# A change to a kernel

A Trainium2 kernel in Tile for eight cores. Each change is traced through the code before it is run; then its result is given, and at the end why.

## The inputs

From the reference program:

~~~python
D_MODEL = 1024
BATCH = 1
SEQ = 256
DEPTH = 1
MEM_LEN = 256
MOBA_HEADS = 8
MOBA_HEAD_DIM = 64
MOBA_BLOCK = 256
MOBA_TOPK = 3
MOBA_Q_CHUNK = 32
RET_HEADS = 4
RET_QK_DIM = 128
RET_V_DIM = 128
RET_CHUNK = 128
ROPE_BASE = 10000.0
MEM_HEADS = 4
MEM_HEAD_DIM = 128
REL_BUCKETS = 32
REL_MAX_DIST = 2048
D_FF = 2816
CONV_WIDTH = 3
EPS = 1e-6
NEG_INF = -1e30
MOBA_W = MOBA_HEADS * MOBA_HEAD_DIM
RET_QK_W = RET_HEADS * RET_QK_DIM
RET_V_W = RET_HEADS * RET_V_DIM
MEM_W = MEM_HEADS * MEM_HEAD_DIM
IN_SIZES = (MOBA_W, MOBA_W, MOBA_W, RET_QK_W, RET_QK_W, RET_V_W, RET_V_W, MEM_W, D_MODEL, D_MODEL, D_MODEL)
IN_SPLIT_AT = tuple(int(s) for s in np.cumsum(IN_SIZES)[:-1])
D_IN = int(sum(IN_SIZES))
kernel_name = "hybrid_moba_retention_memory_block"
_drawn_inputs = setup_float32
def setup_float32(seed: int = 0) -> dict:
    key = jax.random.key(0)
    ks = jax.random.split(key, 18)
    f32 = jnp.float32
    L = DEPTH
    def dense(k, shape, fan_in):
        return jax.random.normal(k, shape, f32) * fan_in ** -0.5
    def gain(k, shape):
        return 1.0 + 0.02 * jax.random.normal(k, shape, f32)
    return {
        "x": jax.random.normal(ks[0], (BATCH, SEQ, D_MODEL), f32),
        "mem": jax.random.normal(ks[1], (BATCH, MEM_LEN, D_MODEL), f32),
        "g_mix": gain(ks[2], (L, D_MODEL)),
        "w_in": dense(ks[3], (L, D_MODEL, D_IN), D_MODEL),
        "rel_bias": 0.5 * jax.random.normal(ks[4], (REL_BUCKETS, MOBA_HEADS), f32),
        "ret_gn_gain": gain(ks[5], (L, RET_V_W)),
        "g_mem": gain(ks[6], (L, D_MODEL)),
        "w_mem_kv": dense(ks[7], (L, D_MODEL, 2 * MEM_W), D_MODEL),
        "w_br_attn": dense(ks[8], (L, MOBA_W, D_MODEL), MOBA_W),
        "w_br_ret": dense(ks[9], (L, RET_V_W, D_MODEL), RET_V_W),
        "w_br_mem": dense(ks[10], (L, MEM_W, D_MODEL), MEM_W),
        "w_out": dense(ks[11], (L, D_MODEL, D_MODEL), D_MODEL),
        "g_ffn": gain(ks[12], (L, D_MODEL)),
        "w_up": dense(ks[13], (L, D_MODEL, 2 * D_FF), D_MODEL),
        "conv_w": dense(ks[14], (L, CONV_WIDTH, 2 * D_FF), CONV_WIDTH),
        "conv_b": 0.02 * jax.random.normal(ks[15], (L, 2 * D_FF), f32),
        "w_down": dense(ks[16], (L, D_FF, D_MODEL), D_FF),
        "g_final": gain(ks[17], (D_MODEL,)),
    }
def setup_float32(seed=0):
    import zlib
    import numpy as np
    out = dict(_drawn_inputs(seed))
    spreads = {}
    factors = {'g_mix': 3.677,
     'ret_gn_gain': 7.899,
     'g_mem': 8.0,
     'g_ffn': 13.132,
     'conv_b': 12.597,
     'g_final': 8.229,
     'rel_bias': 2.822}
    for name, (base, spread) in spreads.items():
        noise = np.random.default_rng([zlib.crc32(name.encode()), seed]).standard_normal(out[name].shape)
        drawn = base * np.exp(spread * noise) if base else spread * noise
        out[name] = jnp.asarray(drawn.astype(out[name].dtype))
    for name, factor in factors.items():
        out[name] = (out[name] * factor).astype(out[name].dtype)
    return out
def setup_inputs():
    return {k: jnp.asarray(v).astype(jnp.bfloat16) for k, v in setup_float32(0).items()}
~~~

## The kernel

This version passes the check below. Parts that the changes do not touch are left out, as marked.

~~~python
import math
import numpy as np
import ml_dtypes
import concourse.bass as bass
from concourse import mybir
from concourse.libnrt import PhysicalAddress, get_dma_mask_from_physical, logical_to_physical_core_id
BF = mybir.dt.bfloat16
F32 = mybir.dt.float32
F32R = mybir.dt.float32r
U16 = mybir.dt.uint16
AF = mybir.ActivationFunctionType
OP = mybir.AluOpType
AX = mybir.AxisListType
EPS = 1e-6
GROUP = [list(range(8))]
def input_shard_spec():
    r8 = ("core_a", "core_b", "hbm")
    pair8 = ("core_b", "hbm", "core_a")
    return {
        "rel_bias": (None, r8),
        "w_br_attn": (None, None, pair8),
        "w_br_ret": (None, None, pair8),
        "w_br_mem": (None, None, pair8),
        "w_out": (None, None, r8),
        "g_ffn": (None, r8),
        "w_down": (None, None, r8),
        "g_final": (r8,),
    }
def _bf(a):
    return np.ascontiguousarray(np.asarray(a, np.float32).astype(ml_dtypes.bfloat16))
# ... lines 31 to 56 left out
def kernel(tc, ins, outs):
# ... lines 58 to 63 left out
    SYNC = mybir.DependencyInfo(mybir.DependencyClass.Sync, mybir.DependencyReason.DATA)
    def after(one, first):
        tc.add_manual_dep(one.ins, first.ins.name, SYNC)
    w_in = ins["w_in"][0]
    w_kv = ins["w_mem_kv"][0]
    from contextlib import ExitStack
    with ExitStack() as st:
        st.enter_context(tc.manual_schedule())
        cp = st.enter_context(tc.sbuf_pool(name="cp", bufs=1))
        wk = st.enter_context(tc.sbuf_pool(name="wk", bufs=2))
        pst = st.enter_context(tc.psum_pool(name="pst", bufs=2))
        psm = st.enter_context(tc.psum_pool(name="psm", bufs=5))
        psz = st.enter_context(tc.psum_pool(name="psz", bufs=1))
        def T(shape, dt, name, pool=cp):
            return pool.tile(shape, dt, name=name)
        def PT(name):
            return pst.tile([128, 1024], BF, name=name, tag="tp")
        def PM(name):
            return psm.tile([128, 512], F32, name=name, tag="mm")
        HALF = [slice(0, 128), slice(128, 256)]
# ... lines 84 to 89 left out
        gm = T([128, 2, 8], BF, "gm")
        nc.sync.dma_start(out=x_sb[0][:], in_=ins["x"][0, 0:128, :])
        nc.scalar.dma_start(out=x_sb[1][:], in_=ins["x"][0, 128:256, :])
        warm = T([128, 512], BF, "warm")
        nc.vector.memset(warm[:], 0.0)
# ... lines 95 to 97 left out
        nc.scalar.activation(hot[:], warm[:, 0:1], AF.Exp)
        nc.gpsimd.dma_start(out=relx[0:32, :], in_=ins["rel_bias"][:, :])
        nc.gpsimd.dma_start(out=oneh[:], in_=onehot_d[:])
        nc.gpsimd.dma_start(out=gm[:, 0, :], in_=ins["g_mix"][0].rearrange("(p k) -> p k", k=8))
        for half, step, base in ((ident, -1, 0), (flip, 1, -127)):
            nc.gpsimd.affine_select(
                out=half, in_=half, compare_op=OP.not_equal, fill=1.0, base=base, pattern=[[step, 128]], channel_multiplier=1
            )
        def keep_warm(n):
            wps = PM("wps")
            while n > 0:
                w = min(n, 4) * 128
                nc.tensor.matmul(wps[:, 0:w], lhsT=warm[:, 0:128], rhs=warm[:, 0:w], start=True, stop=True)
                n -= 4
        pid = nc.partition_id()
        keep_warm(14)
        is_ret = pid < 4
        role = pid // 4
        head = pid % 4
        def wload(dst, src, cond=None):
            kw = {} if cond is None else dict(cond=cond)
            return nc.sync.dma_start(out=dst, in_=src, **kw)
        def pk(w):
            return w.rearrange("(p k) c -> p k c", k=8)
        wa = T([128, 8, 3, 64], BF, "wa")
        for s in range(2):
            wload(wa[:, :, s, :], pk(w_in[:, bass.ds(pid * 64 + 512 * s, 64)]))
        m_sb = [T([128, 1024], BF, f"m{m}") for m in range(2)]
        for m in range(2):
            wload(m_sb[m][:], ins["mem"][0, HALF[m], :], role)
        wload(gm[:, 1, :], ins["g_mem"][0].rearrange("(p k) -> p k", k=8), role)
        wq = T([128, 8, 128], BF, "wq")
        wload(wq[:], pk(w_in[:, bass.ds(pid * 128 + role * 1536 + 1536, 128)]))
        rot = T([128, 512], BF, "rot")
        wload(rot[0:64, :], rot_d[:], is_ret)
        wkr = T([128, 8, 128], BF, "wkr")
        wvr = T([128, 8, 128], BF, "wvr")
        wgr = T([128, 8, 128], BF, "wgr")
        wkm = T([128, 8, 128], BF, "wkm")
        wvm = T([128, 8, 128], BF, "wvm")
        dec = T([128, 256], BF, "dec")
        wload(wkr[:], pk(w_in[:, bass.ds(head * 128 + 2048, 128)]), is_ret)
        km_load = wload(wkm[:], pk(w_kv[:, bass.ds(head * 128, 128)]), role)
        wload(wvr[:], pk(w_in[:, bass.ds(head * 128 + 2560, 128)]), is_ret)
        wload(wvm[:], pk(w_kv[:, bass.ds(head * 128 + 512, 128)]), role)
        wload(dec[:], dec_d[bass.ds(head, 1), :, :].rearrange("o p f -> (o p) f"), is_ret)
        wload(wgr[:], pk(w_in[:, bass.ds(head * 128 + 3072, 128)]), is_ret)
        wload(wa[:, :, 2, :], pk(w_in[:, bass.ds(pid * 64 + 1024, 64)]))
        wz = T([128, 4, 3, 256], BF, "wz")
        for b in range(3):
            wload(wz[:, :, b, :], pk(w_in[:, bass.ds(head * 256 + 4096 + 1024 * b, 256)])[:, bass.ds(role * 4, 4), :])
        wba = T([128, 4, 128], BF, "wba")
        wload(wba[:], ins["w_br_attn"][0].rearrange("(p h) c -> p h c", h=4))
        wbr = T([128, 8, 128], BF, "wbr")
        wload(wbr[0:64, :, :], ins["w_br_ret"][0].rearrange("(p h) c -> p h c", h=8))
        wload(wbr[64:128, :, :], ins["w_br_mem"][0].rearrange("(p h) c -> p h c", h=8))
        wu = T([128, 8, 704], BF, "wu")
        def uload(s, k0, n):
            dst, col, w = (slice(0, 352), 0, 352) if s == 0 else (slice(384, 704), 2816, 320)
            return wload(
                wu[:, k0 : k0 + n, dst],
                ins["w_up"][0][k0 * 128 : (k0 + n) * 128, bass.ds(pid * 352 + col, w)].rearrange("(k p) c -> p k c", p=128),
            )
        def uload_rest():
            return wload(wu[:, :, 352:384], ins["w_up"][0][:, bass.ds(pid * 352 + 2816 + 320, 32)].rearrange("(k p) c -> p k c", p=128))
        ya_all = [T([128, 4, 128], BF, f"ya_all{m}") for m in range(2)]
        yr_all = [T([128, 8, 128], BF, f"yr_all{m}") for m in range(2)]
        mg_all = [T([128, 8, 128], BF, f"mg_all{m}") for m in range(2)]
        h_all = T([128, 2, 8, 128], BF, "h_all")
        ss_all = [T([128, 128], BF, f"ss_all{m}") for m in range(2)]
        a_all = [[T([128, n, 128], BF, f"a_all{m}{i}") for i, n in enumerate((8, 8, 6))] for m in range(2)]
        f_all = [T([128, 8, 132], U16, f"f_all{m}") for m in range(2)]
        z_got = [T([128, 256], BF, f"z_got{b}") for b in range(3)]
        cc = st.enter_context(
            tc.collective(
                replica_groups=GROUP,
                shared_outs=[t[:] for t in (*ya_all, *yr_all, *mg_all, h_all, *(t[0:32, :] for t in ss_all), *a_all[0], *a_all[1], *f_all, *z_got)],
                sems=21,
            )
        )
        sems = list(cc.sems)
        def send(dst, src, pat, **sizes):
            s = sems.pop(0)
            inc = cc.remote_dma_broadcast_einops(dst, src, remote_sem=s, repeat=pat, sizes=sizes or None)
            return (s, inc, dst), cc.last_trigger
        def recv(h):
            cc.wait_inc(h[0], h[1], acquire=[h[2]])
        for t in ss_all:
            nc.vector.memset(t[32:64, :], 0.0)
            nc.vector.memset(t[64:128, :], 0.0)
# ... lines 188 to 201 left out
        ident32 = T([128, 128], F32, "ident32")
        nc.gpsimd.tensor_copy(ident32[:], ident)
        def rsqrt_cols(dst, src):
            nc.gpsimd.tensor_scalar(dst, src, EPS, None, OP.add)
            nc.gpsimd.tensor_tensor(dst, dst, mhalf[:, 0 : src.shape[1]], OP.pow)
        def row_diag(col, nm):
            dg = T([128, 128], F32R, nm)
            nc.vector.tensor_scalar(dg[:], ident32[:], col, None, OP.mult)
            return dg
        def square(src, m, ss):
            junk = wk.tile([128, 1024], BF, name="junk")
            nc.scalar.activation(junk[:], src[m][:], AF.Square, scale=1.0 / 32.0, accum_out=ss[:, m : m + 1])
        def transpose_tiles():
            return [PT("tp"), PT("tp")] + [psm.tile([128, 1024], BF, name="tq", tag="mm") for _ in range(2)]
        def transposed(tps, src, m):
            for q in range(4):
                for k2 in range(2):
                    nc.tensor.transpose(
                        tps[q][:, k2 * 256 + m * 128 : k2 * 256 + m * 128 + 128],
                        src[m][:].rearrange("t (p k) -> t k p", k=8)[:, q * 2 + k2, :],
                        ident,
                    )
        def gained(dstT, tps, gi, k, on_act=False):
            src = tps[k // 2][:, (k % 2) * 256 : (k % 2) * 256 + 256]
            if on_act:
                nc.scalar.activation(dstT[:, k, :], src, AF.Copy, scale=gm32[:, gi, k : k + 1])
            else:
                nc.vector.tensor_scalar(dstT[:, k, :], src, gm32[:, gi, k : k + 1], None, OP.mult)
        def row_scale(rps, dg, rbc):
            for m in range(2):
                nc.tensor.matmul(rps[:, HALF[m]], lhsT=onesq[:], rhs=dg[m][:], start=True, stop=True)
            nc.scalar.activation(rbc[:], rps[:, 0:256], AF.Copy)
        def proj_T(ps, w, xt):
            for k in range(8):
                nc.tensor.matmul(ps, lhsT=w(k), rhs=xt[:, k, :], start=(k == 0), stop=(k == 7))
        def proj_N(ps, w, xt, m):
            for k in range(8):
                nc.tensor.matmul(ps, lhsT=xt[:, k, HALF[m]], rhs=w(k), start=(k == 0), stop=(k == 7))
# ... lines 240 to 245 left out
        transposed(xtp, x_sb, 0)
        bps = PM("bps")
        nc.tensor.matmul(bps[0:1, 0:384], lhsT=relx[:], rhs=oneh[:], start=True, stop=True)
        brow = T([1, 384], BF, "brow")
        brow_done = nc.scalar.activation(brow[:], bps[0:1, 0:384], AF.Copy)
        transposed(xtp, x_sb, 1)
        rsqrt_cols(xrs[:], xss[:])
        toep = T([128, 256], BF, "toep")
        b0 = brow[:]
        nc.gpsimd.dma_start(out=toep[:], in_=bass.AP(tensor=b0.tensor, offset=b0.offset, ap=[list(b0.ap[0]), [1, 128], [1, 256]]))
        after(km_load, brow_done)
        for k in (4, 0, 1, 2, 3):
            gained(xT, xtp, 0, k)
        for k in (6, 7, 5):
            gained(xT, xtp, 0, k, True)
        keep_warm(8)
        xdg = [row_diag(xrs[:, m : m + 1], f"xdg{m}") for m in range(2)]
        xbc = T([128, 256], F32, "xbc")
        qT = T([64, 256], BF, "qT")
        kT = T([64, 256], BF, "kT")
        def moba_qk_proj(split=True):
            qk = PM("qk")
            for j, k in enumerate((4, 6, 0, 7, 1, 2, 5, 3)):
                nc.tensor.matmul(qk[:, 0:256], lhsT=wa[:, k, 0:2, :], rhs=xT[:, k, :], start=(j == 0), stop=(j == 7))
                if split and j == 5:
                    row_scale(PM("xrp"), xdg, xbc)
            return qk
        def moba_qk_evac(qk):
            nc.vector.scalar_tensor_tensor(qT[:], qk[0:64, 0:256], 0.125, xbc[0:64, :], OP.mult, OP.mult)
            nc.vector.tensor_tensor(kT[:], qk[64:128, 0:256], xbc[64:128, :], OP.mult)
        va = T([128, 2, 64], BF, "va")
        pn = T([128, 384], BF, "pn")
        pT = T([128, 384], BF, "pT")
        yaT = T([64, 256], BF, "yaT")
        yT = [T([128, 128], BF, f"yT{m}") for m in range(2)]
        qT2 = T([128, 512], BF, "qT2")
        vr = T([128, 2, 128], BF, "vr")
        tz = T([128, 3, 256], BF, "tz")
        gn = T([128, 1], BF, "gn")
        cw = T([9, 352], BF, "cw")
        def small_loads():
            nc.gpsimd.dma_start(out=cw[8:9, 0:128], in_=ins["g_ffn"][0].rearrange("(o c) -> o c", o=1))
            cwv = ins["conv_w"][0].rearrange("r (s c) -> s r c", s=2)
            for s in range(2):
                nc.gpsimd.dma_start(out=cw[s * 3 : s * 3 + 3, :], in_=cwv[s, :, bass.ds(pid * 352, 352)])
            nc.gpsimd.dma_start(out=cw[6:8, :], in_=ins["conv_b"].rearrange("o (s c) -> (o s) c", s=2)[:, bass.ds(pid * 352, 352)])
        def moba_v():
            vps = PM("vps")
            for m in range(2):
                proj_N(vps[:, m * 64 : m * 64 + 64], lambda k: wa[:, k, 2, :], xT, m)
            return vps
        def moba_vcopy(vps):
            for m in range(2):
                nc.scalar.activation(va[:, m, :], vps[:, m * 64 : m * 64 + 64], AF.Copy, scale=xrs[:, m : m + 1])
        def moba_s(m):
            s = PM("s")
            n = 128 * (m + 1)
            nc.tensor.matmul(s[:, 0:n], lhsT=qT[:, HALF[m]], rhs=kT[:, 0:n], start=True, stop=False)
            nc.tensor.matmul(s[:, 0:128], lhsT=toep[:, HALF[m]], rhs=flip, start=False, stop=(m == 0))
            if m == 1:
                nc.tensor.matmul(s[:, 128:256], lhsT=toep[:, 0:128], rhs=flip, start=False, stop=True)
            return s
        def softmax_a(ps, n, scale, nm):
            mx = T([128, 1], F32, nm + "mx")
            nc.vector.reduce_max(mx[:], ps, axis=AX.X, negate=True)
            if scale is not None:
                nc.vector.tensor_scalar(mx[:], mx[:], scale, None, OP.mult)
            sm = T([128, 1], F32, nm + "sm")
            p = T([128, n], BF, nm + "p")
            nc.scalar.activation(p[:], ps, AF.Exp, bias=mx[:], scale=1.0 if scale is None else scale, accum_out=sm[:])
            return p, sm
        def softmax_b(p, sm, dst):
            nc.vector.reciprocal(sm[:], sm[:])
            nc.vector.tensor_scalar(dst, p[:], sm[:], None, OP.mult)
        def moba_pT(fill=None):
            tpa = PT("tpa")
            for b in range(3):
                nc.tensor.transpose(tpa[:, b * 128 : b * 128 + 128], pn[:, b * 128 : b * 128 + 128], ident)
                if b == 0 and fill is not None:
                    fill()
            nc.scalar.activation(pT[:], tpa[:, 0:384], AF.Copy)
        def moba_y():
            yps = PM("yps")
            nc.tensor.matmul(yps[0:64, 0:256], lhsT=va[:, 0, :], rhs=pT[:, 0:256], start=True, stop=False)
            nc.tensor.matmul(yps[0:64, 128:256], lhsT=va[:, 1, :], rhs=pT[:, 256:384], start=False, stop=True)
            nc.scalar.activation(yaT[:], yps[0:64, 0:256], AF.Copy)
        zown = [psz.tile([128, 512], F32, name="zown0", tag="zz")]
        z_put = [T([128, 256], BF, f"z_put{b}") for b in range(3)]
        wzo = T([128, 3, 4, 128], BF, "wzo")
        xo = T([128, 4, 128], BF, "xo")
        def z_pair(zp, b, side):
            c = slice(128 - side * 128, 256 - side * 128)
            for k in range(4):
                nc.tensor.matmul(zp, lhsT=wz[:, k, b, c], rhs=xT[:, side * 4 + k, :], start=(k == 0), stop=(k == 3))
        def z_mine(side, b):
            c = slice(side * 128, side * 128 + 128)
            for k in range(4):
                nc.tensor.matmul(
                    zown[0][:, b * 128 : b * 128 + 128], lhsT=wz[:, k, b, c], rhs=xT[:, side * 4 + k, 0:128], start=(b == 0 and k == 0), stop=False
                )
        def z_keep(side):
            nc.gpsimd.tensor_copy(xo[:], xT[:, side * 4 : side * 4 + 4, 128:256])
            for b in range(3):
                nc.gpsimd.tensor_copy(wzo[:, b], wz[:, :, b, side * 128 : side * 128 + 128])
        def z_late():
            zown.append(PM("zown1"))
            for b in range(3):
                for k in range(4):
                    nc.tensor.matmul(zown[1][:, b * 128 : b * 128 + 128], lhsT=wzo[:, b, k, :], rhs=xo[:, k, :], start=(b == 0 and k == 0), stop=False)
        def z_join(m):
            for b in range(3):
                nc.tensor.matmul(zown[m][:, b * 128 : b * 128 + 128], lhsT=ident, rhs=z_got[b][:, HALF[m]], start=False, stop=(b == 2))
        def z_gate(m):
            zs = wk.tile([128, 3, 128], F32, name="zs")
            nc.vector.tensor_tensor(
                zs[:],
                zown[m][:, 0:384].rearrange("p (b f) -> p b f", b=3),
                xbc[:, HALF[m]].rearrange("p (o f) -> p o f", o=1).to_broadcast([128, 3, 128]),
                OP.mult,
            )
            nc.scalar.activation(tz[:, :, HALF[m]], zs[:], AF.Tanh, scale=0.5)
        guard = tc.If(is_ret)
        with guard as arm:
            xh = T([128, 2], F32, "xh")
            nc.gpsimd.tensor_scalar(xh[:], xrs[:], 0.5, None, OP.mult)
            x2 = T([128, 2], F32, "x2")
            nc.gpsimd.tensor_tensor(x2[:], xrs[:], xrs[:], OP.mult)
            xe = T([128, 2], F32, "xe")
            nc.gpsimd.tensor_scalar(xe[:], xss[:], EPS, EPS, OP.add, OP.mult)
            nc.gpsimd.dma_start(out=gn[:], in_=ins["ret_gn_gain"][0][bass.ds(head * 128, 128)].rearrange("(p o) -> p o", o=1))
            moba_qk_evac(moba_qk_proj())
            nc.scalar.activation(rot[64:128, 0:256], rot[0:64, 0:256], AF.Copy)
            nc.scalar.activation(rot[64:128, 256:512], rot[0:64, 256:512], AF.Copy, scale=-1.0)
            t1 = T([128, 512], F32, "t1")
            t2 = T([128, 512], F32, "t2")
            def rotary_a(ps, e):
                c = slice(e * 256, e * 256 + 256)
                p = ps[:, 0:256]
                nc.vector.tensor_tensor(t1[:, c], p, rot[:, 0:256], OP.mult)
                nc.vector.tensor_tensor(t2[0:64, c], p[64:128, :], rot[64:128, 256:512], OP.mult)
                nc.vector.tensor_tensor(t2[64:128, c], p[0:64, :], rot[0:64, 256:512], OP.mult)
            def rotary_b(e, eng):
                c = slice(e * 256, e * 256 + 256)
                eng.tensor_tensor(qT2[:, c], t1[:, c], t2[:, c], OP.add)
            rq = PM("rq")
            proj_T(rq[:, 0:256], lambda k: wq[:, k, :], xT)
            rotary_a(rq, 0)
            rotary_b(0, nc.gpsimd)
            small_loads()
            rk = PM("rk")
            proj_T(rk[:, 0:256], lambda k: wkr[:, k, :], xT)
            s0 = moba_s(0)
            s1 = moba_s(1)
            rotary_a(rk, 1)
            e0 = softmax_a(s0[:, 0:128], 128, None, "sa0")
            rotary_b(1, nc.vector)
            vps2 = PM("rv")
            for m in range(2):
                proj_N(vps2[:, HALF[m]], lambda k: wvr[:, k, :], xT, m)
            for m in range(2):
                nc.scalar.activation(vr[:, m, :], vps2[:, HALF[m]], AF.Copy, scale=x2[:, m : m + 1])
            e1 = softmax_a(s1[:, 0:256], 256, None, "sa1")
            gps = [PM(f"rg{m}") for m in range(2)]
            sp = PM("rs")
            nc.tensor.matmul(sp[:, 0:256], lhsT=qT2[:, 256:384], rhs=qT2[:, 0:256], start=True, stop=True)
            nc.tensor.matmul(sp[:, 256:384], lhsT=qT2[:, 384:512], rhs=qT2[:, 128:256], start=True, stop=True)
            sd = T([128, 384], BF, "sd")
            nc.vector.tensor_tensor(sd[:, 0:256], sp[:, 0:256], dec[:], OP.mult)
            nc.vector.tensor_tensor(sd[:, 256:384], sp[:, 256:384], dec[:, 0:128], OP.mult)
            proj_N(gps[0][:, 0:128], lambda k: wgr[:, k, :], xT, 0)
            yp = PM("ryp")
            nc.tensor.matmul(yp[:, 0:128], lhsT=sd[:, 0:128], rhs=vr[:, 0, :], start=True, stop=True)
            nc.tensor.matmul(yp[:, 128:256], lhsT=sd[:, 128:256], rhs=vr[:, 0, :], start=True, stop=False)
            nc.tensor.matmul(yp[:, 128:256], lhsT=sd[:, 256:384], rhs=vr[:, 1, :], start=False, stop=True)
            proj_N(gps[1][:, 0:128], lambda k: wgr[:, k, :], xT, 1)
            vps = moba_v()
            pp = pst.tile([128, 512], F32, name="pp", tag="tp")
            z_pair(pp[:, 0:256], 0, 0)
            tg = T([128, 256], F32, "tg")
            gg = T([128, 256], F32, "gg")
            mv = T([128, 2, 2], F32, "mv")
            bst = [T([128, 6], F32, f"bst{m}") for m in range(2)]
            for m in range(2):
                nc.vector.bn_stats(bst[m][:], yp[:, HALF[m]])
            for m in range(2):
                nc.vector.bn_aggr(mv[:, m, :], bst[m][:])
            softmax_b(*e0, pn[:, 0:128])
            softmax_b(*e1, pn[:, 128:384])
            rsd = T([128, 2], F32, "rsd")
            nc.gpsimd.tensor_tensor(rsd[:], mv[:, :, 1], xe[:], OP.add)
            nc.gpsimd.tensor_tensor(rsd[:], rsd[:], mhalf[:], OP.pow)
            gn32 = T([128, 1], F32, "gn32")
            nc.gpsimd.tensor_scalar(gn32[:], gn[:], 0.5, None, OP.mult)
            for m in range(2):
                nc.scalar.activation(tg[:, HALF[m]], gps[m][:, 0:128], AF.Tanh, scale=xh[:, m : m + 1])
            moba_vcopy(vps)
            z_keep(0)
            nc.scalar.activation(z_put[0][:], pp[:, 0:256], AF.Copy)
            moba_pT()
            z_pair(pp[:, 256:512], 1, 0)
            nc.scalar.activation(z_put[1][:], pp[:, 256:512], AF.Copy)
            pp2 = PM("pp2")
            moba_y()
            z_pair(pp2[:, 0:256], 2, 0)
            nc.scalar.activation(z_put[2][:], pp2[:, 0:256], AF.Copy)
            for m in range(2):
                nc.vector.scalar_tensor_tensor(gg[:, HALF[m]], tg[:, HALF[m]], 1.0, gps[m][:, 0:128], OP.add, OP.mult)
            yc = T([128, 256], F32, "yc")
            for m in range(2):
                nc.vector.tensor_scalar(yc[:, HALF[m]], yp[:, HALF[m]], mv[:, m, 0:1], rsd[:, m : m + 1], OP.subtract, OP.mult)
            tpr = [PT(f"tpr{m}") for m in range(2)]
            for m in range(2):
                yg = T([128, 128], BF, f"yg{m}")
                nc.vector.scalar_tensor_tensor(yg[:], gg[:, HALF[m]], xrs[:, m : m + 1], yc[:, HALF[m]], OP.mult, OP.mult)
                nc.tensor.transpose(tpr[m][:, 0:128], yg[:], ident)
                if m == 0:
                    z_mine(0, 0)
# ... lines 463 to 466 left out
        with arm.Else():
            mss = T([128, 2], F32, "mss")
            mrs = T([128, 2], F32, "mrs")
            mT = T([128, 8, 256], BF, "mT")
            square(m_sb, 0, mss)
            mtp = transpose_tiles()
            qk = moba_qk_proj(False)
            transposed(mtp, m_sb, 0)
            row_scale(PM("xrp"), xdg, xbc)
            transposed(mtp, m_sb, 1)
            nc.vector.tensor_copy(gm32[:, 1, :], gm[:, 1, :])
            junkm = T([128, 1024], BF, "junkm")
            nc.vector.scalar_tensor_tensor(junkm[:], m_sb[1][:], 1.0 / 1024.0, m_sb[1][:], OP.mult, OP.mult, accum_out=mss[:, 1:2])
            rsqrt_cols(mrs[:], mss[:])
            small_loads()
            for k in range(4):
                gained(mT, mtp, 1, k)
            for k in range(4, 8):
                gained(mT, mtp, 1, k, True)
            mdg = [row_diag(mrs[:, m : m + 1], f"mdg{m}") for m in range(2)]
            mbc = T([128, 256], F32, "mbc")
            rq = PM("rq")
            proj_T(rq[:, 0:256], lambda k: wq[:, k, :], xT)
            rk = PM("rk")
            for j, k in enumerate((4, 0, 5, 1, 6, 2, 7, 3)):
                nc.tensor.matmul(rk[:, 0:256], lhsT=wkm[:, k, :], rhs=mT[:, k, :], start=(j == 0), stop=(j == 7))
            mrp = pst.tile([128, 512], F32, name="mrp", tag="tp")
            for m in range(2):
                nc.tensor.matmul(mrp[:, HALF[m]], lhsT=onesq[:], rhs=mdg[m][:], start=True, stop=True)
            nc.scalar.activation(mbc[:], rk[:, 0:256], AF.Copy)
            nc.vector.scalar_tensor_tensor(qT2[:, 0:256], rq[:, 0:256], 128 ** -0.5, xbc[:], OP.mult, OP.mult)
            moba_qk_evac(qk)
            s0 = moba_s(0)
            s1 = moba_s(1)
            nc.vector.tensor_tensor(qT2[:, 256:512], mbc[:], mrp[:, 0:256], OP.mult)
            sps = [PM(f"ms{m}") for m in range(2)]
            pm = T([128, 2, 256], BF, "pm")
            for m in range(2):
                nc.tensor.matmul(sps[m][:, 0:256], lhsT=qT2[:, HALF[m]], rhs=qT2[:, 256:512], start=True, stop=True)
            e0 = softmax_a(s0[:, 0:128], 128, None, "sa0")
            e1 = softmax_a(s1[:, 0:256], 256, None, "sa1")
            es = [softmax_a(sps[m][:, 0:256], 256, None, f"sm{m}") for m in range(2)]
            vps2 = PM("mv")
            for m in range(2):
                proj_N(vps2[:, HALF[m]], lambda k: wvm[:, k, :], mT, m)
            softmax_b(*e0, pn[:, 0:128])
            softmax_b(*e1, pn[:, 128:384])
            vps = moba_v()
            moba_vcopy(vps)
            pp = pst.tile([128, 512], F32, name="pp", tag="tp")
            z_pair(pp[:, 0:256], 0, 1)
            nc.scalar.activation(z_put[0][:], pp[:, 0:256], AF.Copy)
            moba_pT()
            z_keep(1)
            pp2 = PM("pp2")
            z_pair(pp2[:, 0:256], 1, 1)
            for m in range(2):
                nc.scalar.activation(vr[:, m, :], vps2[:, HALF[m]], AF.Copy, scale=mrs[:, m : m + 1])
            for m in range(2):
                softmax_b(*es[m], pm[:, m, :])
            tpm = PT("tpm")
            for m in range(2):
                for kt in range(2):
                    nc.tensor.transpose(tpm[:, kt * 256 + m * 128 : kt * 256 + m * 128 + 128], pm[:, m, kt * 128 : kt * 128 + 128], ident)
            pmT = T([128, 512], BF, "pmT")
            nc.vector.tensor_copy(pmT[:], tpm[:, 0:512])
            nc.vector.tensor_copy(z_put[1][:], pp2[:, 0:256])
            moba_y()
            z_pair(pp2[:, 256:512], 2, 1)
            nc.scalar.activation(z_put[2][:], pp2[:, 256:512], AF.Copy)
            yp = PM("myp")
            for kt in range(2):
                nc.tensor.matmul(yp[:, 0:256], lhsT=vr[:, kt, :], rhs=pmT[:, kt * 256 : kt * 256 + 256], start=(kt == 0), stop=(kt == 1))
            for m in range(2):
                nc.vector.tensor_copy(yT[m][:], yp[:, HALF[m]])
            for b in range(3):
                z_mine(1, b)
        ya_h, yr_h = [], []
        z_sems = [sems.pop(0) for _ in range(3)]
        z_inc = [0]
        def z_swap(bs):
            for arm in tc.SwitchCoreId([mybir.EngineType.Pool], n=256):
                base = arm.logical - arm.logical % 8
                me, you = (logical_to_physical_core_id(base + r, arm.node_id_4, trn_type="TRN2") for r in (arm.logical % 8, arm.logical % 8 ^ 4))
                to = PhysicalAddress.from_phys(you)
                mask = get_dma_mask_from_physical(me, you)
                z_inc[0] = bin(mask).count("1")
                for b in bs:
                    cc.remote_dma(z_got[b][:], z_put[b][:], remote_sem=z_sems[b], pid=to.pnc, routing_id=to.rid, dma_engine_mask=mask)
        def z_recv():
            for b in range(3):
                cc.wait_inc(z_sems[b], z_inc[0], acquire=[z_got[b][:]])
        def ya_send(m):
            ya_h.append(send(ya_all[m][:], yaT[:, HALF[m]], "R (a h) f -> S (R a) h f", a=16, h=4)[0])
        def yr_send(m):
            yr_h.append(send(yr_all[m][:], yT[m][:], "R (a h) f -> S (R a) h f", a=16, h=8)[0])
        z_swap((0, 1))
        ya_send(0)
        z_swap((2,))
        yr_send(0)
        ya_send(1)
        yr_send(1)
        ident2 = T([128, 128], BF, "ident2")
        heads_done = nc.gpsimd.tensor_scalar(ident2[:], ident, 2.0, None, OP.mult)
        wo = T([128, 8, 128], BF, "wo")
        wov = ins["w_out"][0].rearrange("(q e a h) c -> e q a (h c)", e=2, a=16, h=8)
        for e in range(2):
            for q in range(4):
                wo_load = wload(wo[e * 64 + q * 16 : e * 64 + q * 16 + 16, :, :].rearrange("a h c -> a (h c)"), wov[e, q])
                if e == 0 and q == 0:
                    after(wo_load, heads_done)
        uload(0, 0, 2)
        mg_h = []
        pas = [pst.tile([128, 512], F32, name=f"pa{m}", tag="tp") for m in range(2)]
        pbs = {}
        ma = T([128, 256], BF, "ma")
        mps = [T([128, 2, 128], BF, f"mp{m}") for m in range(2)]
        mgs = [T([128, 128], BF, f"mg{m}") for m in range(2)]
        def attn(m):
            recv(ya_h[m])
            for h in range(4):
                nc.tensor.matmul(pas[m][:, 0:128], lhsT=wba[:, h, :], rhs=ya_all[m][:, h, :], start=(h == 0), stop=(h == 3))
        def attn_gate(m):
            nc.vector.scalar_tensor_tensor(ma[:, HALF[m]], tz[:, 0, HALF[m]], 1.0, pas[m][:, 0:128], OP.add, OP.mult)
        def branches(m):
            recv(yr_h[m])
            for b in range(2):
                pbs[m, b] = PM(f"pb{m}{b}")
            for h in range(8):
                for b in range(2):
                    rows = slice(b * 64, b * 64 + 64)
                    nc.tensor.matmul(pbs[m, b][:, 0:128], lhsT=wbr[rows, h, :], rhs=yr_all[m][rows, h, :], start=(h == 0), stop=(h == 7))
        def gated(m, b):
            nc.vector.scalar_tensor_tensor(mps[m][:, b, :], tz[:, 1 + b, HALF[m]], 1.0, pbs[m, b][:, 0:128], OP.add, OP.mult)
        def add_ma(m):
            nc.vector.tensor_tensor(mps[m][:, 0, :], mps[m][:, 0, :], ma[:, HALF[m]], OP.add)
        def merged(m):
            return nc.vector.tensor_tensor(mgs[m][:], mps[m][:, 0, :], mps[m][:, 1, :], OP.add)
        def merge_send(m):
            hnd, _ = send(mg_all[m][:], mgs[m][:], "R (a h) f -> S (R a) h f", a=16, h=8)
            mg_h.append(hnd)
# ... lines 608 to 621 left out
        merge_send(0)
        after(uload(0, 2, 2), d0)
        z_gate(1)
        attn_gate(1)
# ... lines 626 to 629 left out
        merge_send(1)
        after(uload(0, 4, 3), d1)
        nc.scalar.activation(hot[:], epsc[:], AF.Abs_reciprocal_sqrt)
        cps = PT("cps")
        cws = T([128, 3, 8], F32, "cws")
        for i in range(3):
            n, r = (128, 9) if i == 0 else (128, 8) if i == 1 else (96, 8)
            nc.tensor.transpose(cps[0:n, i * 16 : i * 16 + r], cw[0:r, i * 128 : i * 128 + n], ident[0:r, 0:r])
        nc.vector.tensor_copy(cws[:, 0:2, :], cps[:, 0:32].rearrange("p (i e) -> p i e", i=2)[:, :, 0:8])
        nc.vector.tensor_copy(cws[0:96, 2, :], cps[0:96, 32:40])
# ... lines 640 to 642 left out
        def make_diag(i, s, act=(2,)):
            n = 128 if i < 2 else 96
            for t in range(3):
                d = T([n, n], BF, f"dg{i}{s}{t}")
                if t in act:
                    nc.scalar.activation(d[:], ident[0:n, 0:n], AF.Copy, scale=cws[0:n, i, s * 3 + t : s * 3 + t + 1])
                else:
                    nc.vector.tensor_scalar(d[:], ident[0:n, 0:n], cws[0:n, i, s * 3 + t : s * 3 + t + 1], None, OP.mult)
                diag[i, s, t] = d
# ... lines 652 to 661 left out
        def h_mm(m):
            hp = PM("hp")
            nc.tensor.matmul(hp[:, 0:128], lhsT=x_sb[m][:, bass.ds(pid * 128, 128)], rhs=ident2[:], start=True, stop=False)
            for h in range(8):
                nc.tensor.matmul(hp[:, 0:128], lhsT=wo[:, h, :], rhs=mg_all[m][:, h, :], start=False, stop=(h == 7))
            hps.append(hp)
        def h_squares(m):
            hsq = T([128, 128], BF, f"hsq{m}")
            done = nc.scalar.activation(hsq[:], hps[m][:, 0:128], AF.Square, scale=0.5 / 32.0)
            nc.scalar.activation(hT[:, HALF[m]], hps[m][:, 0:128], AF.Copy, scale=0.5)
            hsqs.append(hsq)
            return done
        def h_gain(m):
            hg = T([128, 128], BF, f"hg{m}")
            hg_done = nc.vector.tensor_scalar(hg[:], hps[m][:, 0:128], gf32[:], None, OP.mult)
            hnd, _ = send(h_all[:, m], hg[:], "R p f -> S p R f")
            h_h.append(hnd)
            return hg_done
        def ss_part(m):
            ssp = hps[m][:, 128:256]
            nc.tensor.matmul(ssp, lhsT=onesb[:], rhs=hsqs[m][:], start=True, stop=True)
            ssr = T([4, 128], BF, f"ssr{m}")
            done = nc.vector.tensor_scalar(ssr[:], ssp[0:4, :], 1.0 / 4.0, None, OP.mult)
            hnd, _ = send(ss_all[m][0:32, :], ssr[:], "R p f -> S (R p) f")
            ss_h.append(hnd)
            return done
        wdv = ins["w_down"][0].rearrange("(r j) c -> r j c", j=352)
        def wd_big(eng, r):
            return eng.dma_start(
                out=wd[r * 16 : r * 16 + 16, 0:16, :].rearrange("a (i h) c -> a i (h c)", i=2),
                in_=wdv[r, 0:256, :].rearrange("(i a h) c -> a i (h c)", i=2, h=8),
            )
        def wd_small(eng, r):
            return eng.dma_start(out=wd[r * 16 : r * 16 + 16, 16:22, :], in_=wdv[r, 256:352, :].rearrange("(a h) c -> a h c", h=6))
# ... lines 696 to 698 left out
        h_squares(0)
        after(uload(0, 7, 1), hg0)
        uload_rest()
        uload(1, 0, 1)
# ... lines 703 to 707 left out
        hsq1 = h_squares(1)
        after(uload(1, 1, 3), hsq1)
        uload(1, 4, 2)
        uload(1, 6, 2)
# ... lines 712 to 715 left out
        def ffn_rstd(m):
            recv(ss_h[m])
            sst = pst.tile([128, 512], F32, name="sst", tag="tp")
            nc.tensor.matmul(sst[:, 0:128], lhsT=onesb[:], rhs=ss_all[m][:], start=True, stop=True)
            nc.scalar.activation(rstd[:, HALF[m]], sst[:, 0:128], AF.Abs_reciprocal_sqrt, bias=epsc[:])
        def ffn_up(m, i, s, between=None, lo=0, hi=8):
            if lo == 0:
                ups[m, i, s] = psz.tile([128, 512], F32, name="up", tag="zz") if m == 1 and (i, s) in ((2, 0), (1, 1)) else PM("up")
            c = s * 384 + i * 128
            for k in range(lo, hi):
                nc.tensor.matmul(ups[m, i, s][:, 0:128], lhsT=wu[:, k, c : c + 128], rhs=h_all[:, m, k, :], start=(k == 0), stop=(k == 7))
                if k == 4 and between is not None:
                    between()
        def ffn_up_pair():
            for m in range(2):
                ups[m, 2, 1] = PM("up")
            for k in range(8):
                for m in range(2):
                    nc.tensor.matmul(ups[m, 2, 1][m * 64 : m * 64 + 64, 0:128], lhsT=wu[:, k, 640:704], rhs=h_all[:, m, k, :], start=(k == 0), stop=(k == 7))
        def ffn_u_pair(m):
            r = slice(m * 64, m * 64 + 64)
            nc.vector.tensor_tensor(ub[1][2][0:64, m * 128 + 2 : m * 128 + 130], ups[m, 2, 1][r, 0:128], rstd[r, HALF[m]], OP.mult)
        def ffn_u_rest(m):
            r = slice(96, 128)
            nc.vector.tensor_tensor(ub[1][2][64:96, m * 128 + 2 : m * 128 + 130], ups[m, 2, 0][r, 0:128], rstd[r, HALF[m]], OP.mult)
        def ffn_u(m, i, s):
            n = 128 if i < 2 else 96
            nc.vector.tensor_tensor(ub[s][i][0:n, m * 128 + 2 : m * 128 + 130], ups[m, i, s][0:n, 0:128], rstd[0:n, HALF[m]], OP.mult)
        def ffn_conv(m, i, s):
            n = 128 if i < 2 else 96
            u = ub[s][i]
            lo = m * 128
            cv = ups[m, i, s][0:n, 128:256]
            for t in range(3):
                nc.tensor.matmul(cv, lhsT=diag[i, s, t][:], rhs=u[0:n, lo + t : lo + t + 128], start=(t == 0), stop=(t == 2))
            return cv
        ges, taps = {}, {}
        def ffn_gelu(m, i, cg):
            n = 128 if i < 2 else 96
            ge = T([n, 128], F32, f"ge{m}{i}")
            nc.scalar.activation(ge[:], cg, AF.Gelu, bias=cws[0:n, i, 6:7])
            ges[m, i] = ge
        def tap_first(m, i, s):
            n = 128 if i < 2 else 96
            tp0 = T([n, 128], F32, f"tap{m}{i}{s}")
            nc.scalar.activation(tp0[:], ub[s][i][0:n, m * 128 : m * 128 + 128], AF.Copy, scale=cws[0:n, i, s * 3 : s * 3 + 1])
            taps[m, i, s] = tp0
        def tap_add(m, i, s, t):
            n = 128 if i < 2 else 96
            c = taps[m, i, s]
            nc.vector.scalar_tensor_tensor(
                c[:], ub[s][i][0:n, m * 128 + t : m * 128 + t + 128], cws[0:n, i, s * 3 + t : s * 3 + t + 1], c[:], OP.mult, OP.add
            )
        def tap_rest(m, i, s):
            for t in (1, 2):
                tap_add(m, i, s, t)
            return taps[m, i, s][:]
        def ffn_send(m, i, cu):
            n = 128 if i < 2 else 96
            ac = T([n, 128], BF, f"ac{m}{i}")
            nc.vector.scalar_tensor_tensor(ac[:], cu, cws[0:n, i, 7:8], ges[m, i][:], OP.add, OP.mult)
            hnd, _ = send(a_all[m][i][:], ac[:], "R (a h) f -> S (R a) h f", a=16, h=n // 16)
            a_h[m, i] = hnd
        dps = [None, None]
        def down_start(m):
            dps[m] = pst.tile([128, 512], F32, name="dp", tag="tp")
            nc.tensor.matmul(dps[m][:, 0:128], lhsT=hT[:, HALF[m]], rhs=ident, start=True, stop=False)
        def down(m, i, last=False, between={}):
            recv(a_h[m, i])
            n = (8, 8, 6)[i]
            for h in range(n):
                nc.tensor.matmul(dps[m][:, 0:128], lhsT=a_all[m][i][:, h, :], rhs=wd[:, i * 8 + h, :], start=False, stop=(last and h == n - 1))
                if h in between:
                    between[h]()
# ... lines 790 to 859 left out
        for m in range(2):
# ... lines 861 to 865 left out
            junk2 = wk.tile([128, 128], F32, name="junk2")
# ... lines 867 to 880 left out
        with tc.If(pid == 0):
            for m in range(2):
                cc.wait_inc(f_sems[m], f_inc, acquire=[f_all[m][:]])
                ssf = T([128, 1], F32, f"ssf{m}")
                junk3 = T([128, 8], F32, f"junk3{m}")
# ... lines 886 to 892 left out
~~~

## The check

Each version is built for the chip and then run in the instruction-level simulator with its race detector on. The run must end, and the outputs must be finite and agree with the reference within bounds. A version can fail by a data race, a semaphore race, a deadlock, NaN or inf, wrong values, a read of memory that it has not written, or a refusal by the build. The simulator fills memory that was never written with NaN and refuses most reads of bytes that still belong to an earlier tile. Tile gives a tile its slot at its first write; tiles of one tag take their slots in the order in which the code first writes them, while other ready work may be reordered; a deadlock over slots is found when the kernel is built.

## Change 1, to the kernel above

~~~diff
--- before.py
+++ after.py
@@ -146,6 +146,14 @@
         wz = T([128, 4, 3, 256], BF, "wz")
         for b in range(3):
             wload(wz[:, :, b, :], pk(w_in[:, bass.ds(head * 256 + 4096 + 1024 * b, 256)])[:, bass.ds(role * 4, 4), :])
+        gn = T([128, 1], BF, "gn")
+        cw = T([9, 352], BF, "cw")
+        wload(gn[:], ins["ret_gn_gain"][0][bass.ds(head * 128, 128)].rearrange("(p o) -> p o", o=1), is_ret)
+        wload(cw[8:9, 0:128], ins["g_ffn"][0].rearrange("(o c) -> o c", o=1))
+        cwv = ins["conv_w"][0].rearrange("r (s c) -> s r c", s=2)
+        for t in range(2):
+            wload(cw[t * 3 : t * 3 + 3, :], cwv[t, :, bass.ds(pid * 352, 352)])
+        wload(cw[6:8, :], ins["conv_b"].rearrange("o (s c) -> (o s) c", s=2)[:, bass.ds(pid * 352, 352)])
         wba = T([128, 4, 128], BF, "wba")
         wload(wba[:], ins["w_br_attn"][0].rearrange("(p h) c -> p h c", h=4))
         wbr = T([128, 8, 128], BF, "wbr")
@@ -172,7 +180,7 @@
             tc.collective(
                 replica_groups=GROUP,
                 shared_outs=[t[:] for t in (*ya_all, *yr_all, *mg_all, h_all, *(t[0:32, :] for t in ss_all), *a_all[0], *a_all[1], *f_all, *z_got)],
-                sems=21,
+                sems=22,
             )
         )
         sems = list(cc.sems)
@@ -281,14 +289,6 @@
         qT2 = T([128, 512], BF, "qT2")
         vr = T([128, 2, 128], BF, "vr")
         tz = T([128, 3, 256], BF, "tz")
-        gn = T([128, 1], BF, "gn")
-        cw = T([9, 352], BF, "cw")
-        def small_loads():
-            nc.gpsimd.dma_start(out=cw[8:9, 0:128], in_=ins["g_ffn"][0].rearrange("(o c) -> o c", o=1))
-            cwv = ins["conv_w"][0].rearrange("r (s c) -> s r c", s=2)
-            for s in range(2):
-                nc.gpsimd.dma_start(out=cw[s * 3 : s * 3 + 3, :], in_=cwv[s, :, bass.ds(pid * 352, 352)])
-            nc.gpsimd.dma_start(out=cw[6:8, :], in_=ins["conv_b"].rearrange("o (s c) -> (o s) c", s=2)[:, bass.ds(pid * 352, 352)])
         def moba_v():
             vps = PM("vps")
             for m in range(2):
@@ -372,7 +372,6 @@
             nc.gpsimd.tensor_tensor(x2[:], xrs[:], xrs[:], OP.mult)
             xe = T([128, 2], F32, "xe")
             nc.gpsimd.tensor_scalar(xe[:], xss[:], EPS, EPS, OP.add, OP.mult)
-            nc.gpsimd.dma_start(out=gn[:], in_=ins["ret_gn_gain"][0][bass.ds(head * 128, 128)].rearrange("(p o) -> p o", o=1))
             moba_qk_evac(moba_qk_proj())
             nc.scalar.activation(rot[64:128, 0:256], rot[0:64, 0:256], AF.Copy)
             nc.scalar.activation(rot[64:128, 256:512], rot[0:64, 256:512], AF.Copy, scale=-1.0)
@@ -391,7 +390,6 @@
             proj_T(rq[:, 0:256], lambda k: wq[:, k, :], xT)
             rotary_a(rq, 0)
             rotary_b(0, nc.gpsimd)
-            small_loads()
             rk = PM("rk")
             proj_T(rk[:, 0:256], lambda k: wkr[:, k, :], xT)
             s0 = moba_s(0)
@@ -419,8 +417,8 @@
             nc.tensor.matmul(yp[:, 128:256], lhsT=sd[:, 256:384], rhs=vr[:, 1, :], start=False, stop=True)
             proj_N(gps[1][:, 0:128], lambda k: wgr[:, k, :], xT, 1)
             vps = moba_v()
-            pp = pst.tile([128, 512], F32, name="pp", tag="tp")
-            z_pair(pp[:, 0:256], 0, 0)
+            pp = [pst.tile([128, 512], F32, name="pp", tag="tp")]
+            z_pair(pp[0][:, 0:256], 0, 0)
             tg = T([128, 256], F32, "tg")
             gg = T([128, 256], F32, "gg")
             mv = T([128, 2, 2], F32, "mv")
@@ -440,14 +438,14 @@
                 nc.scalar.activation(tg[:, HALF[m]], gps[m][:, 0:128], AF.Tanh, scale=xh[:, m : m + 1])
             moba_vcopy(vps)
             z_keep(0)
-            nc.scalar.activation(z_put[0][:], pp[:, 0:256], AF.Copy)
+            nc.scalar.activation(z_put[0][:], pp[0][:, 0:256], AF.Copy)
             moba_pT()
-            z_pair(pp[:, 256:512], 1, 0)
-            nc.scalar.activation(z_put[1][:], pp[:, 256:512], AF.Copy)
-            pp2 = PM("pp2")
+            pp += [PM("pp1"), PM("pp2")]
+            z_pair(pp[1][:, 0:256], 1, 0)
+            nc.scalar.activation(z_put[1][:], pp[1][:, 0:256], AF.Copy)
             moba_y()
-            z_pair(pp2[:, 0:256], 2, 0)
-            nc.scalar.activation(z_put[2][:], pp2[:, 0:256], AF.Copy)
+            z_pair(pp[2][:, 0:256], 2, 0)
+            nc.scalar.activation(z_put[2][:], pp[2][:, 0:256], AF.Copy)
             for m in range(2):
                 nc.vector.scalar_tensor_tensor(gg[:, HALF[m]], tg[:, HALF[m]], 1.0, gps[m][:, 0:128], OP.add, OP.mult)
             yc = T([128, 256], F32, "yc")
@@ -478,7 +476,6 @@
             junkm = T([128, 1024], BF, "junkm")
             nc.vector.scalar_tensor_tensor(junkm[:], m_sb[1][:], 1.0 / 1024.0, m_sb[1][:], OP.mult, OP.mult, accum_out=mss[:, 1:2])
             rsqrt_cols(mrs[:], mss[:])
-            small_loads()
             for k in range(4):
                 gained(mT, mtp, 1, k)
             for k in range(4, 8):
@@ -518,8 +515,8 @@
             nc.scalar.activation(z_put[0][:], pp[:, 0:256], AF.Copy)
             moba_pT()
             z_keep(1)
-            pp2 = PM("pp2")
-            z_pair(pp2[:, 0:256], 1, 1)
+            pp2 = [PM("pp1"), PM("pp2")]
+            z_pair(pp2[0][:, 0:256], 1, 1)
             for m in range(2):
                 nc.scalar.activation(vr[:, m, :], vps2[:, HALF[m]], AF.Copy, scale=mrs[:, m : m + 1])
             for m in range(2):
@@ -529,11 +526,11 @@
                 for kt in range(2):
                     nc.tensor.transpose(tpm[:, kt * 256 + m * 128 : kt * 256 + m * 128 + 128], pm[:, m, kt * 128 : kt * 128 + 128], ident)
             pmT = T([128, 512], BF, "pmT")
+            nc.vector.tensor_copy(z_put[1][:], pp2[0][:, 0:256])
             nc.vector.tensor_copy(pmT[:], tpm[:, 0:512])
-            nc.vector.tensor_copy(z_put[1][:], pp2[:, 0:256])
             moba_y()
-            z_pair(pp2[:, 256:512], 2, 1)
-            nc.scalar.activation(z_put[2][:], pp2[:, 256:512], AF.Copy)
+            z_pair(pp2[1][:, 0:256], 2, 1)
+            nc.scalar.activation(z_put[2][:], pp2[1][:, 0:256], AF.Copy)
             yp = PM("myp")
             for kt in range(2):
                 nc.tensor.matmul(yp[:, 0:256], lhsT=vr[:, kt, :], rhs=pmT[:, kt * 256 : kt * 256 + 256], start=(kt == 0), stop=(kt == 1))
@@ -543,6 +540,7 @@
                 z_mine(1, b)
         ya_h, yr_h = [], []
         z_sems = [sems.pop(0) for _ in range(3)]
+        z_done = sems.pop(0)
         z_inc = [0]
         def z_swap(bs):
             for arm in tc.SwitchCoreId([mybir.EngineType.Pool], n=256):
@@ -552,7 +550,8 @@
                 mask = get_dma_mask_from_physical(me, you)
                 z_inc[0] = bin(mask).count("1")
                 for b in bs:
-                    cc.remote_dma(z_got[b][:], z_put[b][:], remote_sem=z_sems[b], pid=to.pnc, routing_id=to.rid, dma_engine_mask=mask)
+                    cc.remote_dma(z_got[b][:], z_put[b][:], remote_sem=z_sems[b], local_sem=z_done, pid=to.pnc, routing_id=to.rid, dma_engine_mask=mask)
+                    cc.wait_inc(z_done, z_inc[0] - (b == 2), acquire_for_writing=[z_put[b][:]])
         def z_recv():
             for b in range(3):
                 cc.wait_inc(z_sems[b], z_inc[0], acquire=[z_got[b][:]])
@@ -566,15 +565,15 @@
         yr_send(0)
         ya_send(1)
         yr_send(1)
+        cc.wait_inc(z_done, 1, acquire_for_writing=[t[:] for t in z_put], block_collective=True)
         ident2 = T([128, 128], BF, "ident2")
         heads_done = nc.gpsimd.tensor_scalar(ident2[:], ident, 2.0, None, OP.mult)
         wo = T([128, 8, 128], BF, "wo")
         wov = ins["w_out"][0].rearrange("(q e a h) c -> e q a (h c)", e=2, a=16, h=8)
         for e in range(2):
-            for q in range(4):
-                wo_load = wload(wo[e * 64 + q * 16 : e * 64 + q * 16 + 16, :, :].rearrange("a h c -> a (h c)"), wov[e, q])
-                if e == 0 and q == 0:
-                    after(wo_load, heads_done)
+            wo_load = wload(wo[e * 64 : e * 64 + 64, :, :].rearrange("(q a) h c -> q a (h c)", q=4), wov[e])
+            if e == 0:
+                after(wo_load, heads_done)
         uload(0, 0, 2)
         mg_h = []
         pas = [pst.tile([128, 512], F32, name=f"pa{m}", tag="tp") for m in range(2)]
~~~

### Trace

1. Hunks in order.
 - `gn` and `cw` are declared earlier and filled by `wload` on the sync queue. `small_loads` and the gpsimd load of `gn` go.
 - `sems` goes from 21 to 22.
 - Retention arm: `pp` becomes a list. `pp[0]` is under tag "tp"; `pp1` and `pp2` are under "mm".
 - Memory arm: `pp2` becomes two "mm" tiles. The copy of `z_put[1]` moves ahead of that of `pmT`.
 - `z_swap` gains `local_sem=z_done` and a wait per transfer. One more wait follows the four sends.
 - `wo` is loaded by two DMAs instead of eight, through a destination view `"(q a) h c -> q a (h c)"`.

2. Does the moved load still fill every byte of `cw` that is read?
 - `cwv[t, :, ...]` goes to `cw[t * 3 : t * 3 + 3, :]`. For t=0 that is rows 0 to 2, for t=1 rows 3 to 5. `conv_b` fills rows 6 and 7, and `g_ffn` fills row 8, columns 0:128.
 - The transposes read 9 rows only for i=0 (columns 0:128), and 8 rows at columns 128:256 and 256:352.
 - So `n, r = (128, 9) if i == 0` keeps row 8 within its written columns. The loop variable is named `t`, but the view's first axis is s, as before.

3. Is `gn` written before its read on the cores that read it?
 - It is loaded with `is_ret`. Its only printed reader is `nc.gpsimd.tensor_scalar(gn32[:], gn[:], ...)` inside `tc.If(is_ret)`, so condition and reader agree.
 - The read follows the write in code, and Tile tracks it through the tile.
 - `head * 128` and `pid * 352` already index other sync loads. No cast or accumulate is involved, so the queue is legal.

4. What goes with the removed gpsimd loads?
 - They carried no explicit wait or manual dependency. `after(km_load, brow_done)` and `after(wo_load, heads_done)` name other instructions.
 - `cw` and `gn` are the same single tiles in `cp`, so SBUF does not grow.

5. Does the count of 22 fit?
 - Printed pops: `ya` 2, `yr` 2, `mg` 2, `h` 2, `ss` 2, `a` 6, which is 16. `z_sems` takes 3, making 19.
 - Two are left from 21, which fits the two `f_sems` used at the end; their assignment is left out. `z_done` is the 22nd.

6. Do the retention arm's five "mm" slots suffice?
 - First writes in order: rs, rg0, ryp, rg1, vps, pp1, yps, pp2.
 - When pp1 is written, rg0, rg1 and ryp are live. rs has been drained by the two `sd` multiplies and vps by `moba_vcopy(vps)`, so two slots are free.
 - pp1 takes one and yps the other. pp2 then needs a release: pp1 is released by the ScalarE copy into `z_put[1]`, yps by the copy into `yaT`.
 - Neither copy needs pp2. PE order is pair 1, y, pair 2; ScalarE order is put 0, pT, put 1, yaT, put 2. No cycle forms.
 - Were slots taken strictly in turn, yps would wait for rg0 and pp2 for ryp. Their last readers `gg` and `yc` need neither yps nor pp2, so that also ends.

7. Tag "tp" in that arm: `pp[0]` is free after `z_put[0]`, where formerly it lived until `z_put[1]`. `tpa` and the two `tpr` tiles need two slots in turn. Pressure falls.

8. The memory arm: first writes run ms0, ms1, mv, vps, pp1, yps, pp2, myp.
 - When pp1 is written, ms0 and ms1 have been read by their Exp, and vps by `moba_vcopy`. mv is live until the `vr` copies, which stand before `moba_y`.
 - pp1 is emptied by the VectorE copy, now ahead of `pmT`. Its only input is `z_pair(pp2[0][:, 0:256], 1, 1)`, issued earlier on PE. `tpm` does not wait for that copy, so the swap closes no loop.

9. Accumulation bits: each `z_pair` begins with `start=(k == 0)`, which clears the whole bank in the quadrants it writes, as the Trainium skill's PSUM page states. The groups now sit in separate banks, so no open group loses its bits.

10. Is `z_done` balanced? Let n be `z_inc[0]`, the bits of the mask.
 - b=0: n increments, wait n. b=1: n, wait n. b=2: n, wait n-1. After `yr_send(1)`: wait 1. The total is 3n on each side.
 - Can one transfer's increments meet another's wait? Transfer b=1 stands after the full wait for b=0, and b=2 after the full wait for b=1. Only transfer 2 is outstanding at the n-1 wait and at the last wait, so all counts belong to it.

11. Is the short wait unsafe for memory? After n-1, one engine may still be reading `z_put[2]`, though `acquire_for_writing=[z_put[b][:]]` is named there.
 - A hazard needs a later write of `z_put[2]`. Its only printed writers are the ScalarE copies in the two arms, before `z_swap`.
 - The four sends between read `yaT` and `yT`, not `z_put`. The last increment is consumed by the wait on 1. Nothing printed writes into the gap.

12. Can the waits hang? They stand on local completion of a DMA already given, not on the partner reaching a wait. The partner's `z_got` is a shared output. `z_recv` keeps its own three semaphores, so no cross-core circle appears.

13. The `wo` load: does it place the same data?
 - Old: q=0..3 went to partitions e*64 + q*16 to +16 from `wov[e, q]`. New: `(q a)` with q=4 gives partition e*64 + q*16 + a from `wov[e][q, a]`.
 - For e=0, q=0, a=0 that is partition 0; q=2, a=5 is 37; e=1, q=3, a=15 is 127. The elements match.
 - The dependency on `heads_done` formerly stood on the first of the eight loads, and now stands on the first of the two.

14. Is that view legal on the destination side?
 - Its dimensions are [16 rows, 4], [1 row, 16], [1, 1024]. The Trainium skill's DMA page warns that a later dimension stepping whole partitions builds and runs but mis-addresses, because partitions come from dim 0.
 - Here the two partition dimensions form one uniform run: 16 steps of one row end exactly where the next q begins. So the destination equals [1 row, 64], [1, 1024], a legal form.
 - The source does not merge: its q step is 256 rows of `w_out`, while 16 a-steps of 8 rows make 128. Whether the destination is folded before the instruction is formed is not in the printed lines. This access stays open.

15. Weighing. Slots, banks, semaphore totals and moved loads close on quoted lines. The riskiest new access is the `wo` destination. Its intended partitions are proved identical, and the target is a contiguous 64-partition block of `wo`. If it were carried unfolded, `wo` would be misplaced and the result would be unwritten reads or wrong values. The n-1 wait ranks below it, closed by the later `cc.wait_inc(z_done, 1, ...)` and by the absence of later writers in the printed code. The forecast is a narrow pass.

Verdict before the run: it passes the check (chance of passing: 56 in 100).

### Result

The version read memory that it had not written, or went out of bounds.

~~~text
concourse.bass_interp.WorkerFailure: Worker process crashed during simulation: 1 (exit code 1), 2 (exit code 1), 3 (exit code 1), 5 (exit code 1), 6 (exit code 1), 7 (exit code 1)
Worker 1 raised ValueError: wo_2280: access pattern [[16384, 4], [1, 16384]] at element offset 0, with 2-byte elements, spans bytes [0, 32768) of each partition, counted from the tensor's first byte there, but the tensor's bytes there are [0, 2048). On trn2 a run past the end does not wrap into the next partition: it lands on whatever is allocated after the tensor in the same one. Keep the access inside the tensor, or allocate one tensor that covers the whole range
(The other workers' errors are in this exception's `raised`, and on stderr.)
~~~

## Trying a fix

Step 14 left this access open. The message shows the unfolded form: on `wo`, `[16384, 4]` is q stepping 16 partitions of 1024 elements, `[1, 16384]` is a, h and c merged, 32768 bytes against 2048. Separate loads per q are needed, since the source cannot merge q with a.

~~~diff
--- before.py
+++ after.py
@@ -572,7 +572,8 @@
         wov = ins["w_out"][0].rearrange("(q e a h) c -> e q a (h c)", e=2, a=16, h=8)
         for e in range(2):
-            wo_load = wload(wo[e * 64 : e * 64 + 64, :, :].rearrange("(q a) h c -> q a (h c)", q=4), wov[e])
-            if e == 0:
-                after(wo_load, heads_done)
+            for q in range(4):
+                wo_load = wload(wo[e * 64 + q * 16 : e * 64 + q * 16 + 16, :, :].rearrange("a h c -> a (h c)"), wov[e, q])
+                if e == 0 and q == 0:
+                    after(wo_load, heads_done)
         uload(0, 0, 2)
         mg_h = []
~~~

Each load now covers 16 partitions, with the partition in dim 0 and 1024 elements in each row, so it stays inside the 2048 bytes. The tile, its size and the semaphore count of 22 are unchanged. The remaining risk is a fault hidden behind this one, chiefly in the `z_done` counts: their declarations in the arms execute nothing, and the later Pool wait collects the total. A pass is more likely than not. Chance of passing: 77 in 100.

The patched version passed the check.

The pass confirms that the `wo` destination was the fault and the restored 16-partition loads cure it, in the simulator and not on a chip. It gives up the merge from eight `wo` loads to two. "Separate loads per q are needed" does not follow: the partition rule binds the SBUF side alone, so a destination with its 64 rows in dim 0 might face the unmerged `wov[e]`. The `toep` load pairs [128, 256] with a three-dimension source, but the first dimension there has size 1. The other hunks passed together, none tested alone.

## Why change 1 failed

Dim 0 alone gives an SBUF operand's partitions, and every later dimension runs along one partition; the message and the Trainium skill's DMA and SBUF pages say so. The earlier loop's `"a h c -> a (h c)"` kept the partition in dim 0. On a chip the merged load would go wrong too (not run): it overwrites whatever follows `wo` in those partitions, and most of `wo` is never loaded.

The trace in hindsight. Step 14 wrote the dimensions correctly and cited the deciding rule. It then said "the destination equals [1 row, 64], [1, 1024]", assuming that `q` and `a` fold together. The view names them as separate dimensions, and the pair that was joined was `a` with `(h c)`.

Step 13's partition e*64 + q*16 + a, and step 15's "proved identical", state the intended map, not the addressed one. Step 15 then forecast a pass over an access left open.

Step 10 also errs, and step 11 takes its running n-1 wait over: `cc.wait_inc` by default executes nothing, and with `acquire_for_writing` holds this core's later writes of `z_put`, not the next transfer, so "Transfer b=1 stands after the full wait for b=0" is false. Several transfers may be in flight on `z_done`. Of the waits on it that the change adds, the one with `block_collective=True` runs, on Pool. The total of 3n and the absence of printed later writers of `z_put` hold. Step 11's "four sends between" miscounts: `ya_send(0)` stands before `z_swap((2,))`, so three sends lie between the n-1 declaration and the last wait. The patched version keeps these lines.

To carry over. When a DMA reads or writes an SBUF tile through a rearranged view, as when several loads are merged into one, write out the view's [step, count] pairs and check that dim 0 alone covers the partitions, and that everything after it stays within one partition's row. A uniform partition run split over two dimensions does not meet that rule.
